# A change to a kernel

A Trainium2 kernel in Tile for eight cores. Each change is traced through the code before it is run; then its result is given, and at the end why.

## The reference

~~~python
import jax, jax.numpy as jnp
from jax import lax
import numpy as np
D_MODEL = 1024
BATCH = 1
SEQ = 256
DEPTH = 2
CHUNK = 64
D_MIX = D_MODEL
POOL_WINDOWS = (2, 4, 8, 16)
N_POOL_GROUPS = len(POOL_WINDOWS)
D_POOL = D_MIX // 4
POOL_GC = D_POOL // N_POOL_GROUPS
D_SGU = D_MIX // 2
SGU_HEADS = 4
SGU_HD = D_SGU // SGU_HEADS
SGU_BLOCK = 128
D_CONV = D_MIX - D_POOL - D_SGU
CONV_W = 3
D_IN = D_POOL + 2 * D_SGU + 3 * D_CONV
SPLITS = (D_POOL, D_POOL + D_SGU, D_POOL + 2 * D_SGU, D_POOL + 2 * D_SGU + D_CONV, D_POOL + 2 * D_SGU + 2 * D_CONV)
D_FF = (7 * D_MODEL) // 2
N_EXPERTS = 8
TOP_K = 2
N_DENSE = (DEPTH + 1) // 2
N_MOE = DEPTH // 2
EPS = 1e-6
kernel_name = "hybrid_pool_sgu_shortconv_moe"
def rmsnorm(x, g):
    xf = x.astype(jnp.float32)
    y = xf * lax.rsqrt(jnp.mean(xf * xf, axis=-1, keepdims=True) + EPS)
    return (y * g.astype(jnp.float32)).astype(x.dtype)
def layernorm(x, g, b):
    xf = x.astype(jnp.float32)
    mu = jnp.mean(xf, axis=-1, keepdims=True)
    var = jnp.mean(jnp.square(xf - mu), axis=-1, keepdims=True)
    y = (xf - mu) * lax.rsqrt(var + EPS)
    return (y * g.astype(jnp.float32) + b.astype(jnp.float32)).astype(x.dtype)
def swiglu(h, w_gate, w_up, w_down):
    return (jax.nn.silu(h @ w_gate) * (h @ w_up)) @ w_down
def pool_mixer(a, pool_w, pool_scale):
    bsz, seq, _ = a.shape
    af = a.astype(jnp.float32).reshape(bsz, seq, N_POOL_GROUPS, POOL_GC)
    cs = jnp.cumsum(af, axis=1)
    pos = jnp.arange(seq)
    outs = []
    for g, w in enumerate(POOL_WINDOWS):
        c = cs[:, :, g]
        c_prev = jnp.pad(c, ((0, 0), (w, 0), (0, 0)))[:, :seq]
        count = jnp.minimum(pos + 1, w).astype(jnp.float32)[None, :, None]
        outs.append((c - c_prev) / count - af[:, :, g])
    d = jnp.stack(outs, axis=2).astype(a.dtype)
    y = jnp.einsum("bsgc,gcd->bsgd", d, pool_w)
    return y.reshape(bsz, seq, D_POOL) * pool_scale
def sgu_mixer(u, v, ln_g, ln_b, w_s, b_s):
    bsz, seq, _ = u.shape
    n_blk = seq // SGU_BLOCK
    vn = layernorm(v, ln_g, ln_b).reshape(bsz, n_blk, SGU_BLOCK, SGU_HEADS, SGU_HD)
    cid = jnp.arange(SGU_BLOCK) // CHUNK
    mask = (cid[:, None] >= cid[None, :]).astype(w_s.dtype)
    mixed = jnp.einsum("hij,bnjhc->bnihc", w_s * mask, vn) + b_s.T[None, None, :, :, None]
    return u * mixed.reshape(bsz, seq, D_SGU)
def short_conv_mixer(gb, gc, xc, conv_w):
    z = gc * xc
    zc = lax.conv_general_dilated(
        z, conv_w[:, None, :], window_strides=(1,), padding=[(CONV_W - 1, 0)],
        dimension_numbers=("NWC", "WIO", "NWC"), feature_group_count=D_CONV)
    return gb * zc
def token_mixer(h, w_in, pool_w, pool_scale, sgu_ln_g, sgu_ln_b, sgu_w, sgu_b, conv_w, group_g, w_out):
    p = h @ w_in
    a, u, v, gb, gc, xc = jnp.split(p, list(SPLITS), axis=-1)
    y_a = pool_mixer(a, pool_w, pool_scale)
    y_b = sgu_mixer(u, v, sgu_ln_g, sgu_ln_b, sgu_w, sgu_b)
    y_c = short_conv_mixer(gb, gc, xc, conv_w)
    y = jnp.concatenate([
        rmsnorm(y_a, group_g[:D_POOL]),
        rmsnorm(y_b, group_g[D_POOL:D_POOL + D_SGU]),
        rmsnorm(y_c, group_g[D_POOL + D_SGU:]),
    ], axis=-1)
    return y @ w_out
def moe_ffn(h, router_w, router_b, w_gate, w_up, w_down):
    bsz, seq, d = h.shape
    t = h.reshape(bsz * seq, d)
    logits = t.astype(jnp.float32) @ router_w.astype(jnp.float32) + router_b.astype(jnp.float32)
    top_v, top_i = lax.top_k(logits, TOP_K)
    gates = jax.nn.softmax(top_v, axis=-1)
    combine = jnp.sum(jax.nn.one_hot(top_i, N_EXPERTS, dtype=jnp.float32) * gates[..., None], axis=1)
    out = jnp.zeros((bsz * seq, d), jnp.float32)
    for e in range(N_EXPERTS):
        y_e = swiglu(t, w_gate[e], w_up[e], w_down[e])
        out = out + combine[:, e:e + 1] * y_e.astype(jnp.float32)
    return out.astype(h.dtype).reshape(bsz, seq, d)
def setup_float32(seed: int = 0) -> dict:
    key = jax.random.key(0)
    ks = jax.random.split(key, 24)
    def nrm(k, shape, scale):
        return jax.random.normal(k, shape, jnp.float32) * scale
    return {
        "x": nrm(ks[0], (BATCH, SEQ, D_MODEL), 1.0),
        "norm1_g": 1.0 + nrm(ks[1], (DEPTH, D_MODEL), 0.05),
        "w_in": nrm(ks[2], (DEPTH, D_MODEL, D_IN), D_MODEL ** -0.5),
        "pool_w": nrm(ks[3], (DEPTH, N_POOL_GROUPS, POOL_GC, POOL_GC), POOL_GC ** -0.5),
        "pool_scale": 1.0 + nrm(ks[4], (DEPTH, D_POOL), 0.1),
        "sgu_ln_g": 1.0 + nrm(ks[5], (DEPTH, D_SGU), 0.05),
        "sgu_ln_b": nrm(ks[6], (DEPTH, D_SGU), 0.02),
        "sgu_w": nrm(ks[7], (DEPTH, SGU_HEADS, SGU_BLOCK, SGU_BLOCK), SGU_BLOCK ** -0.5),
        "sgu_b": 1.0 + nrm(ks[8], (DEPTH, SGU_HEADS, SGU_BLOCK), 0.05),
        "conv_w": nrm(ks[9], (DEPTH, CONV_W, D_CONV), CONV_W ** -0.5),
        "group_g": 1.0 + nrm(ks[10], (DEPTH, D_MIX), 0.05),
        "w_out": nrm(ks[11], (DEPTH, D_MIX, D_MODEL), D_MIX ** -0.5),
        "norm2_g": 1.0 + nrm(ks[12], (DEPTH, D_MODEL), 0.05),
        "ffn_w_gate": nrm(ks[13], (N_DENSE, D_MODEL, D_FF), D_MODEL ** -0.5),
        "ffn_w_up": nrm(ks[14], (N_DENSE, D_MODEL, D_FF), D_MODEL ** -0.5),
        "ffn_w_down": nrm(ks[15], (N_DENSE, D_FF, D_MODEL), D_FF ** -0.5),
        "router_w": nrm(ks[16], (N_MOE, D_MODEL, N_EXPERTS), D_MODEL ** -0.5),
        "router_b": nrm(ks[17], (N_MOE, N_EXPERTS), 0.01),
        "moe_w_gate": nrm(ks[18], (N_MOE, N_EXPERTS, D_MODEL, D_FF), D_MODEL ** -0.5),
        "moe_w_up": nrm(ks[19], (N_MOE, N_EXPERTS, D_MODEL, D_FF), D_MODEL ** -0.5),
        "moe_w_down": nrm(ks[20], (N_MOE, N_EXPERTS, D_FF, D_MODEL), D_FF ** -0.5),
        "final_g": 1.0 + nrm(ks[21], (D_MODEL,), 0.05),
    }
def reference_float32(x, norm1_g, w_in, pool_w, pool_scale, sgu_ln_g, sgu_ln_b, sgu_w, sgu_b, conv_w,
              group_g, w_out, norm2_g, ffn_w_gate, ffn_w_up, ffn_w_down, router_w, router_b,
              moe_w_gate, moe_w_up, moe_w_down, final_g):
    for l in range(DEPTH):
        h = rmsnorm(x, norm1_g[l])
        x = x + token_mixer(h, w_in[l], pool_w[l], pool_scale[l], sgu_ln_g[l], sgu_ln_b[l],
                            sgu_w[l], sgu_b[l], conv_w[l], group_g[l], w_out[l])
        h = rmsnorm(x, norm2_g[l])
        j = l // 2
        if l % 2 == 0:
            x = x + swiglu(h, ffn_w_gate[j], ffn_w_up[j], ffn_w_down[j])
        else:
            x = x + moe_ffn(h, router_w[j], router_b[j], moe_w_gate[j], moe_w_up[j], moe_w_down[j])
    return rmsnorm(x, final_g)
_drawn_inputs = setup_float32
def setup_float32(seed=0):
    import zlib
    import numpy as np
    out = dict(_drawn_inputs(seed))
    spreads = {}
    factors = {'sgu_ln_b': 3.386, 'router_b': 4.577}
    for name, (base, spread) in spreads.items():
        noise = np.random.default_rng([zlib.crc32(name.encode()), seed]).standard_normal(out[name].shape)
        drawn = base * np.exp(spread * noise) if base else spread * noise
        out[name] = __import__('jax').numpy.asarray(drawn.astype(out[name].dtype))
    for name, factor in factors.items():
        out[name] = (out[name] * factor).astype(out[name].dtype)
    return out
def setup_inputs():
    return {k: jnp.asarray(v).astype(jnp.bfloat16) for k, v in setup_float32(0).items()}
def reference(**inputs):
    out = reference_float32(**{k: v.astype(jnp.float32) for k, v in inputs.items()})
    return jax.tree.map(lambda v: v.astype(jnp.bfloat16), out)
~~~

## The kernel

This version passes the check below. Parts that the changes do not touch are left out, as marked.

~~~python
import contextlib
import numpy as np
import ml_dtypes
import concourse.bass as bass
from concourse import mybir
G = [list(range(8))]
BF = mybir.dt.bfloat16
F32 = mybir.dt.float32
U32 = mybir.dt.uint32
AF = mybir.ActivationFunctionType
OP = mybir.AluOpType
EPS = 1e-6
CAP = 88
DEPTH = 3
DEEP = 6
OVERFLOW = True
C8 = ("core_a", "core_b", "hbm")
C4 = ("core_a", "core_b")
def input_shard_spec():
    return {
        "pool_w": (None, C4, None, "hbm"),
        "pool_scale": (None, C8),
# ... lines 23 to 38 left out
def _tables():
    bf = ml_dtypes.bfloat16
    ident = np.eye(128, dtype=np.float32)
    ustrict = np.triu(np.ones((128, 128), np.float32), 1)
    ones = np.ones((128, 128), np.float32)
# ... lines 44 to 55 left out
    iota = np.tile(np.arange(CAP, dtype=np.float32)[None], (128, 1))
# ... lines 57 to 68 left out
def kernel(tc, ins, outs):
# ... lines 70 to 75 left out
    NCH = 7
    FC = 512
    NCB = 644 + CAP
    NR = (256 + CAP - 1) // CAP - 1
    state = {"bulk": [], "depth": DEPTH}
    def bulk(o, s):
        d = nc.sync.dma_start(out=o, in_=s)
        if len(state["bulk"]) >= state["depth"]:
            tc.add_manual_dep(d.ins, state["bulk"][-state["depth"]].ins.name,
                              mybir.DependencyInfo(mybir.DependencyClass.Sync, mybir.DependencyReason.DATA),
                              reason="pace")
        state["bulk"].append(d)
    with contextlib.ExitStack() as es:
        P = es.enter_context(tc.sbuf_pool(name="persist", bufs=1))
        PS = es.enter_context(tc.psum_pool(name="pps", bufs=1))
        cnt = [0]
        def ps(shape, dt=F32, tag="ps"):
            cnt[0] += 1
            return PS.tile(shape, dt, name=f"ps{cnt[0]}", tag=tag, bufs=4)
        def pt_(shape, dt, name):
            return P.tile(shape, dt, name=name)
        wg = [pt_([128, 8, FC], BF, f"wg{i}") for i in range(5)]
        wu = [pt_([128, 8, FC], BF, f"wu{i}") for i in range(5)]
# ... lines 99 to 101 left out
        wd = [pt_([128, 4, 1024], BF, f"wd{i}") for i in range(6)]
        def load_chunk(i, gu=True, dn=True):
            for (t, src) in ((wg[i], "moe_w_gate"), (wu[i], "moe_w_up")) if gu else ():
                v = ins[src][0, 0].rearrange("(k p) f -> p k f", p=128)
                for k in range(0, 8, 2):
                    bulk(t[:, k:k + 2, :], v[:, k:k + 2, i * FC:(i + 1) * FC])
            if not dn:
                return
            v = ins["moe_w_down"][0, 0].rearrange("(k p) f -> p k f", p=128)
            for k in range(4):
                bulk(wd[i][:, k:k + 1, :], v[:, i * 4 + k:i * 4 + k + 1, :])
        def carve(t, off, shape):
            n = int(np.prod(shape[1:]))
            v = t[:].rearrange("p a b -> p (a b)")[0:shape[0], off:off + n]
            if len(shape) == 3:
                v = v.rearrange("p (a b) -> p a b", a=shape[1])
            return v
        cb = pt_([128, 128], BF, "cb")
        cx = pt_([128, NCB - 128], BF, "cx")
        ident, ustrict, ones, ind3 = cb[:, 0:128], cx[:, 0:128], cx[:, 128:256], cx[:, 256:259]
        fi = pt_([128, 256 + CAP], F32, "fi")
        ind24, ind8, iota = fi[:, 0:128], fi[:, 128:256], fi[:, 256:256 + CAP]
        identf = pt_([128, 128], F32, "identf")
        bandt = pt_([128, 514], BF, "bandt")
        band = bandt[:, 0:512].rearrange("p (t i) -> p t i", t=2)
        pidt = pt_([128, 1], F32, "pidt")
        fgb = pt_([128, 128], BF, "fgb")
        rbb = pt_([128, 8], BF, "rbb")
        rw = pt_([128, 8], BF, "rw")
        icol = pt_([128, 1], BF, "icol")
        epst = pt_([128, 1], F32, "epst")
        warm = pt_([128, 1], F32, "warm")
        bufA = pt_([128, 8, 256], BF, "bufA")
        bufB = pt_([128, 8, 256], BF, "bufB")
        po = pt_([128, 8, 2, 128], BF, "po")
        lgr = pt_([128, 8, 2, 9], F32, "lgr")
        finss = pt_([128, 8, 2], F32, "finss")
        x3tok = pt_([128, 2, 128], F32, "x3tok")
        x3p = pt_([128, 256], F32, "x3p")
        R4 = "p r (t f) -> p r t f"
        yag = [bufA[:], bufA[:]]
        far = bufA[:]
        mo_recv = bufA[:].rearrange(R4, t=2)
        ob = bufA[:].rearrange("p r f -> p (r f)").rearrange("p (t d) -> p t d", t=2)
        xag = [bufB[:], bufB[:]]
        htok = bufB[:].rearrange(R4, t=2)
        fin = bufB[:].rearrange(R4, t=2)
        fs = po[:].rearrange("p r t f -> p r (t f)")
        pre = tc.sbuf_pool(name="pre", bufs=1)
        S = pre.__enter__()
        def sb(shape, dt, name, tag=None):
            return S.tile(shape, dt, name=name, tag=tag or name)
        W = [carve(wg[4], 0, [128, 8, 320]), carve(wd[4], 0, [128, 8, 320])]
        wo = [carve(wg[4], 2560, [128, 8, 128]), carve(wd[4], 2560, [128, 8, 128])]
        xt = carve(wu[4], 0, [128, 2, 1024])
        xT0 = carve(wu[4], 2048, [128, 8, 256])
        ffw = wgu5[:].rearrange("p a k f -> p (a k f)").rearrange("p (k f) -> p k f", k=8)
        fd = carve(wd[5], 0, [128, 4, 1024])
        rows = sb([40, 128], BF, "rows")
        nc.vector.memset(rows[:], 0.0)
        rowsg = sb([8, 128], BF, "rowsg")
        def load_win(l):
            w = ins["w_in"][l].rearrange("(k p) c -> p k c", p=128)
            nc.sync.dma_start(out=W[l][:, :, 160:224], in_=w[:, :, bass.ds(pid * 64 + 768, 64)])
            nc.sync.dma_start(out=W[l][:, :, 224:288], in_=w[:, :, bass.ds((pid // 2) * 64, 64)])
            nc.sync.dma_start(out=W[l][:, :, 96:128], in_=w[:, :, bass.ds(pid * 32 + 1536, 32)])
            nc.sync.dma_start(out=W[l][:, :, 128:160], in_=w[:, :, bass.ds(pid * 32 + 1792, 32)])
            nc.sync.dma_start(out=W[l][:, :, 64:96], in_=w[:, :, bass.ds(pid * 32 + 1280, 32)])
            nc.sync.dma_start(out=W[l][:, :, 0:64], in_=w[:, :, bass.ds(pid * 64 + 256, 64)])
        def load_wo(l):
            w = ins["w_out"][l]
            nc.sync.dma_start(out=wo[l][0:64, :, :], in_=w[256:768, :].rearrange("(r p) c -> p r c", p=64))
            nc.sync.dma_start(out=wo[l][64:96, :, :], in_=w[0:256, :].rearrange("(r p) c -> p r c", p=32))
            nc.sync.dma_start(out=wo[l][96:128, :, :], in_=w[768:1024, :].rearrange("(r p) c -> p r c", p=32))
# ... lines 176 to 200 left out
        load_wo(0)
        vg = ins["ffn_w_gate"][0].rearrange("(k p) f -> p k f", p=128)
        vu = ins["ffn_w_up"][0].rearrange("(k p) f -> p k f", p=128)
        for k in range(0, 8, 2):
            bulk(ffw[:, k:k + 2, 0:448], vg[:, k:k + 2, :])
            bulk(ffw[:, k:k + 2, 512:896], vu[:, k:k + 2, 0:384])
        bulk(ffw[:, :, 448:512], vu[:, :, 384:448])
        for k in range(3):
            bulk(fd[:, k, :], ins["ffn_w_down"][0, k * 128:(k + 1) * 128, :])
        bulk(fd[0:64, 3, :], ins["ffn_w_down"][0, 384:448, :])
        load_win(1)
        load_wo(1)
        nc.gpsimd.dma_start(out=fgb[:], in_=ins["final_g"][:].partition_broadcast(128))
        nc.gpsimd.dma_start(out=rbb[:], in_=ins["router_b"][0].partition_broadcast(128))
        nc.gpsimd.dma_start(out=rw[:], in_=ins["router_w"][0])
        for i in range(4):
            load_chunk(i)
        vst = [sb([128, 8, 2, 6], F32, f"vst{l}") for l in range(2)]
        yss = [sb([24, 256], F32, f"yss{l}") for l in range(2)]
        xss = [sb([8, 256], F32, f"xss{i}") for i in range(2)]
        nc.vector.memset(icol[:], 1.0 / 1024)
        nc.vector.memset(epst[:], EPS)
        es.callback(lambda: coll.__exit__(None, None, None))
        shared = [t[:] for t in vst + yss + xss + [bufA, bufB, lgr, finss]]
        coll = tc.collective(replica_groups=G, shared_outs=shared, sems=16)
        cc = coll.__enter__()
        semi = iter(cc.sems)
        def bcast(dst, src, pat, kind="repeat"):
            s = next(semi)
            inc = cc.remote_dma_broadcast_einops(dst, src, remote_sem=s, **{kind: pat})
            cc.wait_inc(s, inc, acquire=[dst])
        def dep(a, b):
            tc.add_manual_dep(a.ins, b.ins.name, mybir.DependencyInfo(mybir.DependencyClass.NoSync, mybir.DependencyReason.SCHED_ONLY), reason="table order")
        def in_order(mark):
            last = {}
            for i in nc.cur_bb.bb.instructions[mark:]:
                if i.engine not in (mybir.EngineType.PE, mybir.EngineType.DVE, mybir.EngineType.Activation):
                    continue
                if i.engine in last:
                    tc.add_manual_dep(i, last[i.engine].name, mybir.DependencyInfo(mybir.DependencyClass.NoSync, mybir.DependencyReason.SCHED_ONLY), reason="program order")
                last[i.engine] = i
        tab = {"use": [], "ld": None}
        def A(*a, **k):
            i = nc.scalar.activation(*a, **k)
            if tab["ld"] is not None:
                dep(i, tab["ld"])
            tab["use"].append(i)
            return i
        def table(name):
            ld = nc.scalar.preload_act_table_set(name)
            for u in tab["use"]:
                dep(ld, u)
            tab["use"] = []
            tab["ld"] = ld
        RSQ = "abs_reciprocal_sqrt_and_small"
        SILU = "silu_and_others"
        table(RSQ)
        def rsqrt(dst, src):
            return A(dst, src, AF.Abs_reciprocal_sqrt, bias=epst[0:src.shape[0], 0:1])
        def scratch():
            cnt[0] += 1
            return ps([128, 256], tag="pd")
        kw = [None]
        def keepwarm(n, src, lhs=None):
            for _ in range(n):
                m = nc.tensor.matmul(kw[0][:, 0:src.shape[-1]], cb[0:src.shape[0], 0:128] if lhs is None else lhs, src, start=True, stop=True)
            return m
# ... lines 268 to 292 left out
        def square(t):
            nc.scalar.activation(junk, xt[:, t, :], AF.Square, scale=1.0 / 32, accum_out=ss0[:, t:t + 1])
# ... lines 295 to 307 left out
        def norm0():
            for t in range(2):
                nc.vector.tensor_scalar(out=dg[:, t, :], in0=ident, scalar1=r0[:, t:t + 1], scalar2=None, op0=OP.mult)
            nc.vector.tensor_tensor(out=ms0[:], in0=r0[:], in1=r0[:], op=OP.mult)
            return r0, ms0, rb0
        def between0():
            pb0 = ps([128, 256])
            for t in range(2):
                nc.tensor.matmul(pb0[:, t * 128:(t + 1) * 128], onesf[:], dg[:, t, :], start=True, stop=True)
            nc.vector.tensor_copy(rb0[:], pb0[:])
            ptr = ps([128, 40], BF)
            nc.tensor.transpose(ptr[:], rows[:], ident[0:40, 0:40])
            nc.vector.tensor_copy(cols[:], ptr[:])
            nc.gpsimd.tensor_tensor(out=dgw[64:96, :, :], in0=ident[64:96, 64:96].unsqueeze(1).broadcast_to([32, 6, 32]), in1=cols[64:96, 15:21].unsqueeze(2).broadcast_to([32, 6, 32]), op=OP.mult)
        WT = []
        def prep(l):
            pt = ps([128, 128], BF)
            nc.tensor.transpose(pt[:], sguw[:, l, :], ident)
            wt = sb([128, 128], BF, f"wt{l}")
            nc.vector.memset(wt[64:128, 0:64], 0.0)
            nc.scalar.copy(wt[0:64, :], pt[0:64, :])
            nc.scalar.copy(wt[64:128, 64:128], pt[64:128, 64:128])
            WT.append(wt)
        def mixer(l, xT, norm, xres, feed=None, between=None):
            pav_ = ps([128, 2, 128], tag="pd")
            pav = [pav_[:, t, :] for t in range(2)]
            def av(k):
                for t in range(2):
                    nc.tensor.matmul(pav[t], xT[:, k, t * 128:(t + 1) * 128], W[l][:, k, 160:288], start=(k == 0 and t == 0), stop=(k == 7 and t == 1))
# ... lines 337 to 353 left out
            pT1 = ps([128, 256], tag="pd")
            pT2 = ps([128, 256], tag="pd")
# ... lines 356 to 413 left out
            yT = sb([128, 256], BF, f"yT{l}", tag="yT")
# ... lines 415 to 434 left out
        def gather_x(i, xn, gcol):
            xb = sb([128, 256], BF, f"xb{i}", tag="xb")
            nc.vector.tensor_scalar(out=xb[:], in0=xn[:], scalar1=gcol, scalar2=None, op0=OP.mult)
            bcast(xag[i], xb[:], "R p f -> S p R f")
            sq = sb([128, 256], BF, f"sq{i}", tag="sq")
            nc.scalar.activation(sq[:], xn[:], AF.Square)
            xs = sb([128, 256], F32, f"xs{i}")
            nc.scalar.copy(xs[:], xn[:])
            p1 = ps([1, 256])
            nc.tensor.matmul(p1[:], ones[:, 0:1], sq[:], start=True, stop=True)
            s1 = sb([1, 256], F32, f"s1{i}", tag="row")
            nc.vector.tensor_copy(s1[:], p1[:])
            bcast(xss[i][:], s1[:], "R p f -> S (R p) f")
            keepwarm(13, xb[:])
            def norm():
                rt = mt = None
                if i == 1:
                    pmt = ps([128, 2])
                    for t in range(2):
                        pm_i = nc.tensor.matmul(pmt[:, t:t + 1], xss[1][:, t * 128:(t + 1) * 128], ind8[0:8, 0:1], start=True, stop=True)
                    rt = sb([128, 2], F32, "rt2")
                    rsqrt(rt[:], pmt[:])
                    mt = sb([128, 2], F32, "ms2")
                    nc.vector.tensor_tensor(out=mt[:], in0=rt[:], in1=rt[:], op=OP.mult)
                pb = ps([128, 256])
                pb_i = nc.tensor.matmul(pb[:], ind8[0:8, :], xss[i][:], start=True, stop=True)
                if i == 1:
                    dep(pb_i, pm_i)
                rb = sb([128, 256], F32, f"rb{i}", tag="rb")
                rsqrt(rb[:], pb[:])
                return rt, mt, rb
            return norm, xs
        x1 = mixer(0, xT0, norm0, xres, feed, between0)
        load_chunk(4, dn=False)
        norm1, x1s = gather_x(0, x1, gs[0])
        act = sb([128, 4, 256], BF, "act")
        pdn = [ps([128, 2, 256], tag="pd") for m in range(4)]
        def ffn_down(f):
            n = 128 if f < 3 else 64
            for m in range(8):
                nc.tensor.matmul(pdn[m // 2][:, m % 2, :], fd[0:n, f, m * 128:(m + 1) * 128], act[0:n, f, :], start=(f == 0 and m % 2 == 0), stop=(f == 3 and m % 2 == 1))
        for f in range(4):
            n = 128 if f < 3 else 64
            pg = ps([128, 256])
            for k in range(8):
                lhs = ffw[:, k, f * 128:f * 128 + 128]
                nc.tensor.matmul(pg[:], lhs, xag[0][:, k, :], start=(k == 0), stop=(k == 7))
            if f == 0:
                _, _, rb1 = norm1()
                table(SILU)
            if f < 3:
                pu = ps([128, 256])
                for k in range(8):
                    nc.tensor.matmul(pu[:], ffw[:, k, 512 + f * 128:640 + f * 128], xag[0][:, k, :], start=(k == 0), stop=(k == 7))
                u_in, r_in = pu[:], rb1[:]
            else:
                u_in, r_in = pg[64:128, :], rb1[64:128, :]
            tg = sb([128, 256], F32, f"tg{f}", tag=f"t{1 + f % 2}")
            nc.vector.tensor_tensor(out=tg[0:n, :], in0=pg[0:n, :], in1=rb1[0:n, :], op=OP.mult)
            A(tg[0:n, :], tg[0:n, :], AF.Silu)
            tu = sb([128, 256], F32, f"tu{f}", tag=f"t{3 + f % 2}")
            nc.vector.tensor_tensor(out=tu[0:n, :], in0=u_in, in1=r_in, op=OP.mult)
            nc.vector.tensor_tensor(out=act[0:n, f, :], in0=tg[0:n, :], in1=tu[0:n, :], op=OP.mult)
            if f > 0:
                ffn_down(f - 1)
        ffn_down(3)
        for m in range(4):
            if m % 2 == 0:
                nc.vector.tensor_copy(fs[:, 2 * m:2 * m + 2, :], pdn[m][:])
            else:
                nc.scalar.copy(fs[:, 2 * m:2 * m + 2, :], pdn[m][:])
        bcast(far, fs, "R p S f -> S p R f", kind="rearrange")
        state["depth"] = DEEP
        load_chunk(5)
        table(RSQ)
        kw[0] = scratch()
        keepwarm(8, fs[:, 7, :])
        prep(1)
        psum_r = ps([128, 256])
        nc.tensor.matmul(psum_r[:], identf[:], x1s[:], start=True, stop=False)
        for r in range(8):
            nc.tensor.matmul(psum_r[:], ident, far[:, r, :], start=False, stop=(r == 7))
        norm2, x2s = gather_x(1, psum_r, gs[2])
        x3 = mixer(1, xag[1], norm2, x2s)
        load_chunk(4, gu=False)
        xb = sb([128, 256], BF, "xb3", tag="xb")
        nc.vector.tensor_scalar(out=xb[:], in0=x3[:], scalar1=gs[1], scalar2=None, op0=OP.mult)
        sq = sb([128, 256], BF, "sq3", tag="sq")
        nc.scalar.activation(sq[:], x3[:], AF.Square)
        pl = ps([128, 2, 9])
        pt = ps([128, 2, 128], BF)
        for t in range(2):
            nc.tensor.matmul(pl[:, t, 0:8], xb[:, t * 128:(t + 1) * 128], rw[:], start=True, stop=True)
        for t in range(2):
            nc.tensor.matmul(pl[:, t, 8:9], sq[:, t * 128:(t + 1) * 128], icol[:], start=True, stop=True)
        for t in range(2):
            nc.tensor.transpose(pt[:, t, :], xb[:, t * 128:(t + 1) * 128], ident)
# ... lines 532 to 538 left out
        in_order(mark)
        def pf(shape, name, dt=F32):
            return pt_(shape, dt, name)
        lsum = pf([128, 2, 9], "lsum")
# ... lines 543 to 548 left out
        mi = pf([128, 2, 8], "mi", U32)
# ... lines 550 to 553 left out
        sel = pf([128, 2, 2], "sel")
        nc.vector.tensor_scalar(out=sel[:], in0=mi[:, :, 0:2], scalar1=pidt[:], scalar2=None, op0=OP.is_equal)
        mkb = pf([128, 2], "mkb", BF)
        nc.vector.tensor_tensor(out=mkb[:], in0=sel[:, :, 0], in1=sel[:, :, 1], op=OP.add)
        ppos = ps([128, 3])
        nc.tensor.matmul(ppos[:, 0:1], ustrict, mkb[:, 0:1], start=True, stop=True)
        nc.tensor.matmul(ppos[:, 1:2], ones, mkb[:, 0:1], start=True, stop=False)
        nc.tensor.matmul(ppos[:, 1:2], ustrict, mkb[:, 1:2], start=False, stop=True)
        nc.tensor.matmul(ppos[:, 2:3], ones, mkb[:, 0:1], start=True, stop=False)
        nc.tensor.matmul(ppos[:, 2:3], ones, mkb[:, 1:2], start=False, stop=True)
        mr = pf([128, 2], "mr")
        nc.vector.tensor_tensor(out=mr[:], in0=mkb[:], in1=rt[:], op=OP.mult)
        pos = pf([128, 3], "pos")
        nc.vector.tensor_copy(pos[:], ppos[:])
        gate = pf([128, 2, 2], "gate")
        wt_ = pf([128, 2], "wt_")
        cnti = pf([128, 1], "cnti", mybir.dt.int32)
        def gates(after):
            for j in range(2):
                dep(nc.vector.tensor_tensor(out=gate[:, :, j], in0=m8[:, :, j], in1=m8[:, :, 1 - j], op=OP.subtract), after)
            A(gate[:], gate[:], AF.Tanh, scale=0.5)
            nc.vector.tensor_scalar(out=gate[:], in0=gate[:], scalar1=0.5, scalar2=0.5, op0=OP.mult, op1=OP.add)
            nc.vector.tensor_tensor(out=gate[:], in0=gate[:], in1=sel[:], op=OP.mult)
            nc.vector.tensor_tensor(out=wt_[:], in0=gate[:, :, 0], in1=gate[:, :, 1], op=OP.add)
            dep(nc.vector.tensor_copy(cnti[:], pos[:, 2:3]), after)
            px = ps([128, 2, 128], tag="pd")
            for t in range(2):
                nc.tensor.transpose(px[:, t, :], x3p[:, t * 128:(t + 1) * 128], identf[:])
            nc.scalar.copy(x3tok[:], px[:])
        pre.__exit__(None, None, None)
        L = es.enter_context(tc.sbuf_pool(name="late", bufs=1, reuse_waits="tile"))
        wg.append(L.tile([128, 8, FC], BF, name="wg6"))
        wu.append(L.tile([128, 8, FC], BF, name="wu6"))
        wd.append(L.tile([128, 4, 1024], BF, name="wd6"))
        load_chunk(6)
        M = L
        def moe_round(first):
            ssel = M.tile([128, 2, CAP], BF, name="ssel", bufs=1)
            swt = M.tile([128, 2, CAP], BF, name="swt", bufs=1)
            for t in range(2):
                ss_i = nc.vector.tensor_scalar(out=ssel[:, t, :], in0=iota, scalar1=pos[:, t:t + 1], scalar2=mr[:, t:t + 1], op0=OP.is_equal, op1=OP.mult)
            hsel = M.tile([128, 8, CAP], BF, name="hsel", bufs=1)
            for q in range(2):
                pgt = ps([128, 4, CAP], tag="pd")
                for kk in range(4):
                    for t in range(2):
                        nc.tensor.matmul(pgt[:, kk, :], htok[:, q * 4 + kk, t, :], ssel[:, t, :], start=(t == 0), stop=(t == 1))
                if q == 0:
                    nc.vector.tensor_copy(hsel[:, 0:4, :], pgt[:])
                else:
                    nc.scalar.copy(hsel[:, 4:8, :], pgt[:])
            if first:
                gates(ss_i)
            for t in range(2):
                nc.vector.tensor_scalar(out=swt[:, t, :], in0=iota, scalar1=pos[:, t:t + 1], scalar2=wt_[:, t:t + 1], op0=OP.is_equal, op1=OP.mult)
            swT = M.tile([CAP, 2, 128], BF, name="swT", bufs=1)
            py = []
            acts = {}
            def down(i):
                for f, m in ([(f, m) for f in range(4) for m in range(8)] if i < NCH - 1 else
                             [(f, h * 4 + m) for h in range(2) for f in range(4) for m in range(4)]):
                    if True:
                        nc.tensor.matmul(py[m // 4][:, m % 4, :], wd[i][:, f, m * 128:(m + 1) * 128], acts[i][:, f, :],
                                         start=(i == 0 and f == 0 and m % 4 == 0), stop=(i == NCH - 1 and f == 3 and m % 4 == 3))
            for i in range(NCH):
                pg = ps([128, 4, CAP])
                pu = ps([128, 4, CAP])
                for f in range(4):
                    for k in range(8):
                        nc.tensor.matmul(pg[:, f, :], wg[i][:, k, f * 128:(f + 1) * 128], hsel[:, k, :], start=(k == 0), stop=(k == 7))
                for f in range(4):
                    for k in range(8):
                        nc.tensor.matmul(pu[:, f, :], wu[i][:, k, f * 128:(f + 1) * 128], hsel[:, k, :], start=(k == 0), stop=(k == 7))
                sg = M.tile([128, 4, CAP], BF, name="sg", bufs=2)
                A(sg[:], pg[:], AF.Silu)
                a = M.tile([128, 4, CAP], BF, name="a", bufs=2)
                for hh in range(2):
                    nc.vector.tensor_tensor(out=a[:, hh * 2:hh * 2 + 2, :], in0=sg[:, hh * 2:hh * 2 + 2, :], in1=pu[:, hh * 2:hh * 2 + 2, :], op=OP.mult)
                acts[i] = a
                if i == 0:
                    pst = ps([CAP, 2, 128], BF, tag="pd")
                    for t in range(2):
                        nc.tensor.transpose(pst[:, t, :], swt[:, t, :], ident)
                    nc.vector.tensor_copy(swT[:], pst[:])
                    py += [ps([128, 4, CAP], tag="pd") for h in range(2)]
                if i > 0:
                    down(i - 1)
            down(NCH - 1)
            yT_ = M.tile([128, 8, CAP], BF, name="yT_", bufs=1)
            nc.vector.tensor_copy(yT_[:, 0:4, :], py[0][:])
            nc.scalar.copy(yT_[:, 4:8, :], py[1][:])
            yb = M.tile([CAP, 1024], BF, name="yb", bufs=1)
            for h in range(2):
                pyt = ps([CAP, 512], BF, tag="pd")
                for m in range(4):
                    nc.tensor.transpose(pyt[:, m * 128:(m + 1) * 128], yT_[:, h * 4 + m, :], ident)
                if h == 0:
                    nc.vector.tensor_copy(yb[:, 0:512], pyt[:])
                else:
                    nc.scalar.copy(yb[:, 512:1024], pyt[:])
            for h in range(2):
                for t in range(2):
                    pc = ps([128, 4, 128])
                    nc.tensor.matmul(pc[:].rearrange("p a b -> p (a b)"), swT[:, t, :], yb[:, h * 512:(h + 1) * 512], start=True, stop=True)
                    dst = po[:, h * 4:(h + 1) * 4, t, :]
                    if not first:
                        nc.vector.tensor_tensor(out=dst, in0=dst, in1=pc[:], op=OP.add)
                    elif t == 0:
                        nc.vector.tensor_copy(dst, pc[:])
                    else:
                        nc.scalar.copy(dst, pc[:])
        moe_round(True)
        if OVERFLOW:
            count = nc.values_load(cnti[0:1, 0:1], min_val=0, max_val=256)
            with tc.If(count > CAP):
                with tc.For_i(0, NR):
                    nc.vector.tensor_scalar(out=pos[:, 0:2], in0=pos[:, 0:2], scalar1=-float(CAP), scalar2=None, op0=OP.add)
                    moe_round(False)
        tab["use"], tab["ld"] = [nc.scalar.copy(warm[:], po[:, 7, 1, 0:1])], None
        table(RSQ)
        bcast(mo_recv, po[:], "R p S t f -> S p R t f", kind="rearrange")
        pr = ps([128, 256])
        for r in range(8):
            nc.tensor.matmul(pr[:], ident, mo_recv[:, r, :, :].rearrange("p t f -> p (t f)"), start=(r == 0), stop=(r == 7))
        x4 = M.tile([128, 2, 128], F32, name="x4")
        nc.vector.tensor_tensor(out=x4[:].rearrange("p t f -> p (t f)"), in0=pr[:], in1=x3tok[:].rearrange("p t f -> p (t f)"), op=OP.add)
        x4g = M.tile([128, 2, 128], BF, name="x4g")
        nc.vector.tensor_tensor(out=x4g[:], in0=x4[:], in1=fgb[:].unsqueeze(1).broadcast_to([128, 2, 128]), op=OP.mult)
        bcast(fin, x4g[:], "R p t f -> S p R t f")
        ss4 = M.tile([128, 2], F32, name="ss4")
        j4 = M.tile([128, 2, 128], F32, name="j4")
        for t in range(2):
            nc.scalar.activation(j4[:, t, :], x4[:, t, :], AF.Square, scale=1.0 / 32, accum_out=ss4[:, t:t + 1])
        bcast(finss[:], ss4[:], "R p t -> S p R t")
        fs_ = M.tile([128, 2], F32, name="fs_")
        nc.vector.tensor_reduce(out=fs_[:], in_=finss[:].rearrange("p r t -> p t r"), axis=mybir.AxisListType.X, op=OP.add)
        rsqrt(fs_[:], fs_[:])
        obv = [ob[:, t, :].rearrange("p (r f) -> p r f", r=8) for t in range(2)]
        nc.vector.tensor_scalar(out=obv[0], in0=fin[:, :, 0, :], scalar1=fs_[:, 0:1], scalar2=None, op0=OP.mult)
        nc.scalar.activation(obv[1][:, 0:5, :], fin[:, 0:5, 1, :], AF.Copy, scale=fs_[:, 1:2])
        nc.vector.tensor_scalar(out=obv[1][:, 5:8, :], in0=fin[:, 5:8, 1, :], scalar1=fs_[:, 1:2], scalar2=None, op0=OP.mult)
        for t in range(2):
            (nc.sync if t == 0 else nc.scalar).dma_start(out=out[0, t * 128:(t + 1) * 128, :], in_=ob[:, t, :])
~~~

## The check

Each version is built for the chip and then run in the instruction-level simulator with its race detector on. The run must end, and the outputs must be finite and agree with the reference within bounds. A version can fail by a data race, a semaphore race, a deadlock, NaN or inf, wrong values, a read of memory that it has not written, or a refusal by the build. The simulator fills memory that was never written with NaN and refuses most reads of bytes that still belong to an earlier tile. Tile gives a tile its slot at its first write; tiles of one tag take their slots in the order in which the code first writes them, while other ready work may be reordered; a deadlock over slots is found when the kernel is built.

## Change 1, to the kernel above

~~~diff
--- before.py
+++ after.py
@@ -132,20 +132,20 @@
         epst = pt_([128, 1], F32, "epst")
         warm = pt_([128, 1], F32, "warm")
         bufA = pt_([128, 8, 256], BF, "bufA")
-        bufB = pt_([128, 8, 256], BF, "bufB")
+        bufB = pt_([128, 8, 260], BF, "bufB")
+        yrv = pt_([CAP, 8, 128], BF, "yrv")
         po = pt_([128, 8, 2, 128], BF, "po")
         lgr = pt_([128, 8, 2, 9], F32, "lgr")
-        finss = pt_([128, 8, 2], F32, "finss")
-        x3tok = pt_([128, 2, 128], F32, "x3tok")
         x3p = pt_([128, 256], F32, "x3p")
         R4 = "p r (t f) -> p r t f"
         yag = [bufA[:], bufA[:]]
         far = bufA[:]
         mo_recv = bufA[:].rearrange(R4, t=2)
         ob = bufA[:].rearrange("p r f -> p (r f)").rearrange("p (t d) -> p t d", t=2)
-        xag = [bufB[:], bufB[:]]
-        htok = bufB[:].rearrange(R4, t=2)
-        fin = bufB[:].rearrange(R4, t=2)
+        xag = [bufB[:, :, 0:256], bufB[:, :, 0:256]]
+        htok = bufB[:, :, 0:256].rearrange(R4, t=2)
+        fin = bufB[:, :, 0:256].rearrange(R4, t=2)
+        finss = bufB[:, :, 256:260].bitcast(F32)
         fs = po[:].rearrange("p r t f -> p r (t f)")
         pre = tc.sbuf_pool(name="pre", bufs=1)
         S = pre.__enter__()
@@ -221,7 +221,7 @@
         nc.vector.memset(icol[:], 1.0 / 1024)
         nc.vector.memset(epst[:], EPS)
         es.callback(lambda: coll.__exit__(None, None, None))
-        shared = [t[:] for t in vst + yss + xss + [bufA, bufB, lgr, finss]]
+        shared = [t[:] for t in vst + yss + xss + [bufA, bufB, yrv, lgr]]
         coll = tc.collective(replica_groups=G, shared_outs=shared, sems=16)
         cc = coll.__enter__()
         semi = iter(cc.sems)
@@ -465,6 +465,7 @@
                 return rt, mt, rb
             return norm, xs
         x1 = mixer(0, xT0, norm0, xres, feed, between0)
+        state["depth"] = DEEP
         load_chunk(4, dn=False)
         norm1, x1s = gather_x(0, x1, gs[0])
         act = sb([128, 4, 256], BF, "act")
@@ -504,7 +505,6 @@
             else:
                 nc.scalar.copy(fs[:, 2 * m:2 * m + 2, :], pdn[m][:])
         bcast(far, fs, "R p S f -> S p R f", kind="rearrange")
-        state["depth"] = DEEP
         load_chunk(5)
         table(RSQ)
         kw[0] = scratch()
@@ -573,13 +573,28 @@
                 dep(nc.vector.tensor_tensor(out=gate[:, :, j], in0=m8[:, :, j], in1=m8[:, :, 1 - j], op=OP.subtract), after)
             A(gate[:], gate[:], AF.Tanh, scale=0.5)
             nc.vector.tensor_scalar(out=gate[:], in0=gate[:], scalar1=0.5, scalar2=0.5, op0=OP.mult, op1=OP.add)
+            dep(nc.vector.tensor_copy(cnti[:], pos[:, 2:3]), after)
+            mif = pf([128, 2, 2], "mif")
+            dep(nc.vector.tensor_copy(mif[:], mi[:, :, 0:2]), after)
+            oh = pf([128, 2, 2, 8], "oh")
+            ohw = pf([128, 2, 2, 8], "ohw")
+            for j in range(2):
+                for t in range(2):
+                    nc.vector.tensor_scalar(out=oh[:, j, t, :], in0=iota[:, 0:8], scalar1=mif[:, t, j:j + 1], scalar2=None, op0=OP.is_equal)
+                    nc.vector.tensor_scalar(out=ohw[:, j, t, :], in0=oh[:, j, t, :], scalar1=gate[:, t, j:j + 1], scalar2=None, op0=OP.mult)
+            mk8 = pf([128, 2, 8], "mk8", BF)
+            nc.vector.tensor_tensor(out=mk8[:], in0=oh[:, 0], in1=oh[:, 1], op=OP.add)
+            nc.vector.tensor_tensor(out=wt8[:], in0=ohw[:, 0], in1=ohw[:, 1], op=OP.add)
+            pp8 = ps([128, 2, 8])
+            nc.tensor.matmul(pp8[:, 0, :], ustrict, mk8[:, 0, :], start=True, stop=True)
+            nc.tensor.matmul(pp8[:, 1, :], ones, mk8[:, 0, :], start=True, stop=False)
+            nc.tensor.matmul(pp8[:, 1, :], ustrict, mk8[:, 1, :], start=False, stop=True)
+            nc.vector.tensor_copy(pos8[:], pp8[:])
             nc.vector.tensor_tensor(out=gate[:], in0=gate[:], in1=sel[:], op=OP.mult)
             nc.vector.tensor_tensor(out=wt_[:], in0=gate[:, :, 0], in1=gate[:, :, 1], op=OP.add)
-            dep(nc.vector.tensor_copy(cnti[:], pos[:, 2:3]), after)
-            px = ps([128, 2, 128], tag="pd")
-            for t in range(2):
-                nc.tensor.transpose(px[:, t, :], x3p[:, t * 128:(t + 1) * 128], identf[:])
-            nc.scalar.copy(x3tok[:], px[:])
+        pos8 = pf([128, 2, 8], "pos8")
+        wt8 = pf([128, 2, 8], "wt8")
+        nc.gpsimd.memset(po[:], 0.0)
         pre.__exit__(None, None, None)
         L = es.enter_context(tc.sbuf_pool(name="late", bufs=1, reuse_waits="tile"))
         wg.append(L.tile([128, 8, FC], BF, name="wg6"))
@@ -587,14 +602,15 @@
         wd.append(L.tile([128, 4, 1024], BF, name="wd6"))
         load_chunk(6)
         M = L
-        def moe_round(first):
-            ssel = M.tile([128, 2, CAP], BF, name="ssel", bufs=1)
-            swt = M.tile([128, 2, CAP], BF, name="swt", bufs=1)
+        last_sg = [None]
+        sw8T = M.tile([CAP, 8, 2, 128], BF, name="sw8T")
+        def select(tag, after=None):
+            ssel = M.tile([128, 2, CAP], BF, name="ssel" + tag, tag="ssel", bufs=1)
             for t in range(2):
                 ss_i = nc.vector.tensor_scalar(out=ssel[:, t, :], in0=iota, scalar1=pos[:, t:t + 1], scalar2=mr[:, t:t + 1], op0=OP.is_equal, op1=OP.mult)
-            hsel = M.tile([128, 8, CAP], BF, name="hsel", bufs=1)
+            hsel = M.tile([128, 8, CAP], BF, name="hsel" + tag, bufs=1)
             for q in range(2):
-                pgt = ps([128, 4, CAP], tag="pd")
+                pgt = ps([128, 4, CAP])
                 for kk in range(4):
                     for t in range(2):
                         nc.tensor.matmul(pgt[:, kk, :], htok[:, q * 4 + kk, t, :], ssel[:, t, :], start=(t == 0), stop=(t == 1))
@@ -602,91 +618,122 @@
                     nc.vector.tensor_copy(hsel[:, 0:4, :], pgt[:])
                 else:
                     nc.scalar.copy(hsel[:, 4:8, :], pgt[:])
-            if first:
-                gates(ss_i)
-            for t in range(2):
-                nc.vector.tensor_scalar(out=swt[:, t, :], in0=iota, scalar1=pos[:, t:t + 1], scalar2=wt_[:, t:t + 1], op0=OP.is_equal, op1=OP.mult)
-            swT = M.tile([CAP, 2, 128], BF, name="swT", bufs=1)
-            py = []
-            acts = {}
-            def down(i):
-                for f, m in ([(f, m) for f in range(4) for m in range(8)] if i < NCH - 1 else
-                             [(f, h * 4 + m) for h in range(2) for f in range(4) for m in range(4)]):
-                    if True:
-                        nc.tensor.matmul(py[m // 4][:, m % 4, :], wd[i][:, f, m * 128:(m + 1) * 128], acts[i][:, f, :],
-                                         start=(i == 0 and f == 0 and m % 4 == 0), stop=(i == NCH - 1 and f == 3 and m % 4 == 3))
-            for i in range(NCH):
-                pg = ps([128, 4, CAP])
-                pu = ps([128, 4, CAP])
-                for f in range(4):
-                    for k in range(8):
-                        nc.tensor.matmul(pg[:, f, :], wg[i][:, k, f * 128:(f + 1) * 128], hsel[:, k, :], start=(k == 0), stop=(k == 7))
-                for f in range(4):
-                    for k in range(8):
-                        nc.tensor.matmul(pu[:, f, :], wu[i][:, k, f * 128:(f + 1) * 128], hsel[:, k, :], start=(k == 0), stop=(k == 7))
-                sg = M.tile([128, 4, CAP], BF, name="sg", bufs=2)
-                A(sg[:], pg[:], AF.Silu)
-                a = M.tile([128, 4, CAP], BF, name="a", bufs=2)
-                for hh in range(2):
-                    nc.vector.tensor_tensor(out=a[:, hh * 2:hh * 2 + 2, :], in0=sg[:, hh * 2:hh * 2 + 2, :], in1=pu[:, hh * 2:hh * 2 + 2, :], op=OP.mult)
-                acts[i] = a
-                if i == 0:
-                    pst = ps([CAP, 2, 128], BF, tag="pd")
-                    for t in range(2):
-                        nc.tensor.transpose(pst[:, t, :], swt[:, t, :], ident)
-                    nc.vector.tensor_copy(swT[:], pst[:])
-                    py += [ps([128, 4, CAP], tag="pd") for h in range(2)]
-                if i > 0:
-                    down(i - 1)
-            down(NCH - 1)
-            yT_ = M.tile([128, 8, CAP], BF, name="yT_", bufs=1)
+            if after is not None:
+                after(ss_i)
+            return hsel
+        def hidden(i, hsel):
+            pg = ps([128, 4, CAP])
+            pu = ps([128, 4, CAP])
+            for f in range(4):
+                for k in range(8):
+                    nc.tensor.matmul(pg[:, f, :], wg[i][:, k, f * 128:(f + 1) * 128], hsel[:, k, :], start=(k == 0), stop=(k == 7))
+            for f in range(4):
+                for k in range(8):
+                    nc.tensor.matmul(pu[:, f, :], wu[i][:, k, f * 128:(f + 1) * 128], hsel[:, k, :], start=(k == 0), stop=(k == 7))
+            sg = M.tile([128, 4, CAP], BF, name="sg", bufs=2)
+            last_sg[0] = A(sg[:], pg[:], AF.Silu)
+            a = M.tile([128, 4, CAP], BF, name="a", bufs=2)
+            for hh in range(2):
+                nc.vector.tensor_tensor(out=a[:, hh * 2:hh * 2 + 2, :], in0=sg[:, hh * 2:hh * 2 + 2, :], in1=pu[:, hh * 2:hh * 2 + 2, :], op=OP.mult)
+            return a
+        def down(i, a, py, first, last):
+            for f in range(4):
+                for m in range(8):
+                    nc.tensor.matmul(py[m // 4][:, m % 4, :], wd[i][:, f, m * 128:(m + 1) * 128], a[:, f, :],
+                                     start=(first and f == 0 and m % 4 == 0), stop=(last and f == 3 and m % 4 == 3))
+        def y_copy(tag, py):
+            yT_ = M.tile([128, 8, CAP], BF, name="yT" + tag, bufs=1)
             nc.vector.tensor_copy(yT_[:, 0:4, :], py[0][:])
             nc.scalar.copy(yT_[:, 4:8, :], py[1][:])
-            yb = M.tile([CAP, 1024], BF, name="yb", bufs=1)
+            return yT_
+        def combine_weights(e):
+            swt = M.tile([128, 2, CAP], BF, name="swt", bufs=2)
+            for t in range(2):
+                nc.vector.tensor_scalar(out=swt[:, t, :], in0=iota, scalar1=pos8[:, t, e:e + 1], scalar2=wt8[:, t, e:e + 1], op0=OP.is_equal, op1=OP.mult)
+            pst = ps([CAP, 2, 128], BF)
+            for t in range(2):
+                nc.tensor.transpose(pst[:, t, :], swt[:, t, :], ident)
+            nc.scalar.copy(sw8T[:, e], pst[:])
+        hsel = select("", gates)
+        py = None
+        acts = {}
+        for i in range(NCH - 1):
+            acts[i] = hidden(i, hsel)
+            if i == 0:
+                py = [ps([128, 4, CAP], tag="pd") for h in range(2)]
+            else:
+                down(i - 1, acts[i - 1], py, i == 1, False)
+            if 1 <= i <= 4:
+                combine_weights(2 * i - 2)
+                combine_weights(2 * i - 1)
+        down(NCH - 2, acts[NCH - 2], py, False, True)
+        yT_ = y_copy("", py)
+        def overflow_round():
+            nc.vector.tensor_scalar(out=pos[:, 0:2], in0=pos[:, 0:2], scalar1=-float(CAP), scalar2=None, op0=OP.add)
+            hso = select("o")
+            swt = M.tile([128, 2, CAP], BF, name="swto", tag="swt", bufs=2)
+            for t in range(2):
+                nc.vector.tensor_scalar(out=swt[:, t, :], in0=iota, scalar1=pos[:, t:t + 1], scalar2=wt_[:, t:t + 1], op0=OP.is_equal, op1=OP.mult)
+            pst = ps([CAP, 2, 128], BF)
+            for t in range(2):
+                nc.tensor.transpose(pst[:, t, :], swt[:, t, :], ident)
+            swT = M.tile([CAP, 2, 128], BF, name="swT", bufs=1)
+            nc.vector.tensor_copy(swT[:], pst[:])
+            pyo = [ps([128, 4, CAP], tag="pd") for h in range(2)]
+            for i in range(NCH):
+                down(i, hidden(i, hso), pyo, i == 0, i == NCH - 1)
+            yTo = y_copy("o", pyo)
+            ybo = M.tile([CAP, 1024], BF, name="ybo", tag="yb", bufs=1)
             for h in range(2):
-                pyt = ps([CAP, 512], BF, tag="pd")
+                pyt = ps([CAP, 512], BF)
                 for m in range(4):
-                    nc.tensor.transpose(pyt[:, m * 128:(m + 1) * 128], yT_[:, h * 4 + m, :], ident)
-                if h == 0:
-                    nc.vector.tensor_copy(yb[:, 0:512], pyt[:])
-                else:
-                    nc.scalar.copy(yb[:, 512:1024], pyt[:])
+                    nc.tensor.transpose(pyt[:, m * 128:(m + 1) * 128], yTo[:, h * 4 + m, :], ident)
+                nc.scalar.copy(ybo[:, h * 512:(h + 1) * 512], pyt[:])
             for h in range(2):
                 for t in range(2):
                     pc = ps([128, 4, 128])
-                    nc.tensor.matmul(pc[:].rearrange("p a b -> p (a b)"), swT[:, t, :], yb[:, h * 512:(h + 1) * 512], start=True, stop=True)
+                    nc.tensor.matmul(pc[:].rearrange("p a b -> p (a b)"), swT[:, t, :], ybo[:, h * 512:(h + 1) * 512], start=True, stop=True)
                     dst = po[:, h * 4:(h + 1) * 4, t, :]
-                    if not first:
-                        nc.vector.tensor_tensor(out=dst, in0=dst, in1=pc[:], op=OP.add)
-                    elif t == 0:
-                        nc.vector.tensor_copy(dst, pc[:])
-                    else:
-                        nc.scalar.copy(dst, pc[:])
-        moe_round(True)
+                    nc.vector.tensor_tensor(out=dst, in0=dst, in1=pc[:], op=OP.add)
         if OVERFLOW:
             count = nc.values_load(cnti[0:1, 0:1], min_val=0, max_val=256)
             with tc.If(count > CAP):
                 with tc.For_i(0, NR):
-                    nc.vector.tensor_scalar(out=pos[:, 0:2], in0=pos[:, 0:2], scalar1=-float(CAP), scalar2=None, op0=OP.add)
-                    moe_round(False)
-        tab["use"], tab["ld"] = [nc.scalar.copy(warm[:], po[:, 7, 1, 0:1])], None
+                    overflow_round()
+        L6 = NCH - 1
+        a6 = hidden(L6, hsel)
+        po_src = po[:]
+        py2 = [ps([CAP, 512], tag="pd") for h in range(2)]
+        for h in range(2):
+            for m in range(4):
+                nc.tensor.matmul(py2[h][:, m * 128:(m + 1) * 128], yT_[:, h * 4 + m, :], ident, start=(m == 0), stop=False)
+        for f in range(4):
+            for h in range(2):
+                nc.tensor.matmul(py2[h][:], a6[:, f, :], wd[L6][:, f, h * 512:(h + 1) * 512], start=False, stop=(f == 3))
+        bcast(mo_recv, po_src, "R p S t f -> S p R t f", kind="rearrange")
+        tc.add_manual_dep(cc.last_trigger.ins, last_sg[0].ins.name, mybir.DependencyInfo(mybir.DependencyClass.Sync, mybir.DependencyReason.DATA), reason="after the weights")
+        yb = M.tile([CAP, 1024], BF, name="yb", bufs=1)
+        nc.vector.tensor_copy(yb[:, 0:512], py2[0][:])
+        cp_i = nc.scalar.copy(yb[:, 512:1024], py2[1][:])
+        bcast(yrv[:], yb[:].rearrange("p (S f) -> p S f", S=8), "R p S f -> S p R f", kind="rearrange")
+        tab["use"], tab["ld"] = [cp_i], None
         table(RSQ)
-        bcast(mo_recv, po[:], "R p S t f -> S p R t f", kind="rearrange")
-        pr = ps([128, 256])
+        px4 = ps([128, 2, 128])
+        for t in range(2):
+            nc.tensor.matmul(px4[:, t, :], x3p[:, t * 128:(t + 1) * 128], identf[:], start=(t == 0), stop=False)
         for r in range(8):
-            nc.tensor.matmul(pr[:], ident, mo_recv[:, r, :, :].rearrange("p t f -> p (t f)"), start=(r == 0), stop=(r == 7))
-        x4 = M.tile([128, 2, 128], F32, name="x4")
-        nc.vector.tensor_tensor(out=x4[:].rearrange("p t f -> p (t f)"), in0=pr[:], in1=x3tok[:].rearrange("p t f -> p (t f)"), op=OP.add)
-        x4g = M.tile([128, 2, 128], BF, name="x4g")
-        nc.vector.tensor_tensor(out=x4g[:], in0=x4[:], in1=fgb[:].unsqueeze(1).broadcast_to([128, 2, 128]), op=OP.mult)
-        bcast(fin, x4g[:], "R p t f -> S p R t f")
-        ss4 = M.tile([128, 2], F32, name="ss4")
+            nc.tensor.matmul(px4[:].rearrange("p t f -> p (t f)"), ident, mo_recv[:, r, :, :].rearrange("p t f -> p (t f)"), start=False, stop=False)
+        for t in range(2):
+            for e in range(8):
+                nc.tensor.matmul(px4[:, t, :], sw8T[:, e, t, :], yrv[:, e, :], start=False, stop=(t == 1 and e == 7))
+        x4g = M.tile([128, 260], BF, name="x4g")
         j4 = M.tile([128, 2, 128], F32, name="j4")
         for t in range(2):
-            nc.scalar.activation(j4[:, t, :], x4[:, t, :], AF.Square, scale=1.0 / 32, accum_out=ss4[:, t:t + 1])
-        bcast(finss[:], ss4[:], "R p t -> S p R t")
+            nc.scalar.activation(j4[:, t, :], px4[:, t, :], AF.Square, scale=1.0 / 32, accum_out=x4g[:, 256 + 2 * t:258 + 2 * t].bitcast(F32))
+        nc.vector.tensor_tensor(out=x4g[:, 0:256].rearrange("p (t f) -> p t f", t=2), in0=px4[:], in1=fgb[:].unsqueeze(1).broadcast_to([128, 2, 128]), op=OP.mult)
+        bcast(bufB[:].bitcast(U32), x4g[:].bitcast(U32), "R p f -> S p R f")
         fs_ = M.tile([128, 2], F32, name="fs_")
-        nc.vector.tensor_reduce(out=fs_[:], in_=finss[:].rearrange("p r t -> p t r"), axis=mybir.AxisListType.X, op=OP.add)
+        nc.vector.tensor_reduce(out=fs_[:], in_=finss.rearrange("p r t -> p t r"), axis=mybir.AxisListType.X, op=OP.add)
         rsqrt(fs_[:], fs_[:])
         obv = [ob[:, t, :].rearrange("p (r f) -> p r f", r=8) for t in range(2)]
         nc.vector.tensor_scalar(out=obv[0], in0=fin[:, :, 0, :], scalar1=fs_[:, 0:1], scalar2=None, op0=OP.mult)
~~~

### Trace

1. Hunks in order.
   - Persist tiles: `bufB` grows to `[128, 8, 260]`. `yrv` `[88, 8, 128]` is new. `finss` and `x3tok` go. `xag`, `htok` and `fin` become slices 0:256, and `finss` becomes columns 256:260 viewed as F32.
   - `shared` gains `yrv` and loses `finss`.
   - `DEEP` is set earlier.
   - `gates` gains `mif, oh, ohw, mk8, pp8` and writes `pos8, wt8`. The `x3tok` transposes go, and `po` gets a gpsimd memset.
   - `moe_round` is split into `select`, `hidden`, `down`, `y_copy`, `combine_weights` and `overflow_round`. Chunk 6 runs after the `If`.
   - The tail has `py2`, `yb`, the `yrv` broadcast, `px4` and one joint broadcast into `bufB`.

2. `bufB` layout. A row is 260*2 = 520 B, and columns 256:260 start at byte 512; both are multiples of 4. The view gives `finss` `[128, 8, 2]`. The U32 view gives destination `[128, 8, 130]` against source `[128, 130]`, matching `"R p f -> S p R f"`. Source columns 256:260 are filled by `accum_out=x4g[:, 256 + 2 * t:258 + 2 * t].bitcast(F32)`, one F32 at 256 and one at 258. Columns 0:256 come from the multiply with `fgb`. Every byte is written before sending.

3. Semaphores. The old tail took three from `semi` (`mo_recv`, `fin`, `finss`). The new tail takes `mo_recv`, `yrv` and `bufB`, also three, so the pool of 16 sees the same demand.

4. `DEEP` moved. `bulk` then makes each load wait for the sixth earlier one instead of the third. That only loosens pacing. The load of `wg[4]` still waits on readers of the `W[0]` carve through tile tracking, and `W[1]` sits in `wd[4]`, which `dn=False` skips.

5. `gates` arithmetic. `mif` holds the two indices as F32. `oh[:, j, t, :]` is the one-hot over 8, and `ohw` multiplies by `gate` before the in-place `gate*sel`; program order gives that write-after-read edge. `mk8` for expert e equals what core e has in `mkb`. `pp8[:, 0]` is the strict prefix, and `pp8[:, 1]` is ones on block 0 plus the strict prefix on block 1, as `ppos` has. The second `start=True` clears bits in the bank but not data, and group 0 is already complete (the Trainium skill's PSUM page). `pos8` and `wt8` are bound before `select("", gates)` runs.

6. Do `hsel` and `hselo` share one slot? If the default tag were the Python variable, both would be "hsel" with `bufs=1`, and `hidden(L6, hsel)` after the `If` would block it. `pt_` returns `P.tile(shape, dt, name=name)` with no variable and no tag, in a `bufs=1` pool, and dozens of those tiles live together; the name must serve as tag. So `hsel`/`hselo` and `yT`/`yTo` are separate. `ssel`/`sselo` share a tag, but `ssel` is dead after `pgt`. `ybo` and `yb` share a tag in sequence.

7. PSUM slots. Tag "ps" has 4: `pgt` twice, `pp8`, then `pg, pu` per chunk and one `pst` per combine, all short-lived. Tag "pd" has 4: `py` 2, freed by `y_copy` before the `If`; `pyo` 2 inside; `py2` 2 after. Combine trips: i=1 gives 0,1; i=2 gives 2,3; i=3 gives 4,5; i=4 gives 6,7, so all eight `sw8T` slices are written. No cycle appears.

8. Chunk counts. The main loop runs chunks 0..5. `down(i-1)` at i=1..5 covers 0..4, `start` at i==1, and then chunk 5 closes with last=True. `py2` adds `yT_` through `ident`: lhsT `[128, 88]`, rhs `[128, 128]`, out `[88, 128]`. m=0 starts and clears the bank bits, so m=1..3 overwrite their columns. Then `a6[:, f, :]` against `wd[6]` columns h*512.. adds over all 512, exactly one 2 KiB bank. Columns S*128+f of `yb` match destination core S.

9. `px4` bank. t=0 starts, and t=1 without start finds clear bits and overwrites. Then 8 `mo_recv` and 16 `sw8T` products add. `x3p.T @ identf` is the old transpose, now in an fp32 group like `psum_r`'s opening matmul. `sw8T[:, e, t, :]` has 88 rows, as does `yrv[:, e, :]`. ScalarE and VectorE both read this bank; Tile serialises two engines on one bank. The multiply takes one PSUM input, which is legal.

10. Values. Core e's slot s holds its token with position s, scaled by `mr`. Receivers select the same slot with `pos8`, weighted by `wt8`, which is zero for unrouted tokens. Positions of 88 or more match no iota value, and those tokens arrive through `po`: zero plus the overflow terms, using `wt_`. NR = 343//88-1 = 2, unchanged, and the loop covers all 7 chunks. Unfilled slots give zero activations, so `yrv` is finite.

11. Does the `po` memset overtake the earlier remote read of `fs`? `fs` is a view of `po`, so Tile sees the overlap and must place the gpsimd write after the broadcast's access. How far a broadcast's local completion is tracked is not printed. Partial evidence: `xb1` reuses the slot of `xb0`, also a broadcast source, though a later exchange lies between. This stays a modest risk.

12. Remote writes into buffers still in use. `bufA`: a peer sending `po` has received this core's `htok` part, made after `x3` and so after the `yag` reads. The added Sync edge holds the trigger behind `last_sg[0]`, which at that line is chunk 6's Silu, in the block after the `If`. `bufB`: a peer sends its final row only after receiving `yrv` from all cores. Each `yb` depends on `a6`, then `hsel`, then the local `htok` reads, and overflow reads of `htok` precede `po`. `yrv` has no earlier reader. No unordered overlap follows.

13. Deadlock between exchanges: each core triggers `mo_recv` from local work alone, before any wait on it, and `yrv` likewise needs no peer beyond that. Activation tables: `cp_i` needs `py2`, hence the last Silu, so `table(RSQ)` lands after it.

14. Space in bytes, persist. Weights: 40960+40960+16384+49152 = 147456 (taking `wgu5`, in a left-out line, as 2*8*512 bf16). Other printed tiles, rounded up to 32 B, about 20864; printed `pf` tiles about 832; left-out ones a few hundred. About 169.5 K.
    Late: 24576 + sw8T 4096 + ssel 352 + hsel 2816 + yT 2816 + sg, a 2816 + swt 704 + swT 512 + yb 2048 + x4g, j4, fs_ about 1600 = about 42.3 K.
    The sum is about 211.8 K against 208 KiB = 212992, so it fits with about 1 KiB left. The skill gives 208 KiB as approximate. `pre` must fit beside a persist pool 1472 B larger; its total cannot be formed from the printed lines, but the visible tiles are far below 43 K.

15. Weighing. No certain fault was found. Residual risks are the narrow space sum, the early `po` memset against the `fs` send, and the unprinted meaning of `cc.last_trigger`. The riskiest new access is the joint write into peers' `bufB` over `htok`; the wait inside `bcast(yrv[:], ...)`, whose data `px4` needs, closes it. The forecast is a pass.

Verdict before the run: it passes the check (chance of passing: 80 in 100).

### Result

The version passed the check.

## Why change 1 passed

A near version produced NaN or inf:

~~~text
concourse.bass_interp.WorkerFailure: Worker process crashed during simulation: 1 (exit code 1), 4 (exit code 1), 5 (exit code 1), 6 (exit code 1), 8 (exit code 1)
Worker 1 raised bass_rust.NonfiniteError: x4g_2622 has 1 nan elements, 0.0030048076923076925%
(The other workers' errors are in this exception's `raised`, and on stderr.)
~~~

From that version to this one:

~~~diff
--- before.py
+++ after.py
@@ -732,5 +732,5 @@
             nc.scalar.activation(j4[:, t, :], px4[:, t, :], AF.Square, scale=1.0 / 32, accum_out=x4g[:, 256 + 2 * t:258 + 2 * t].bitcast(F32))
         nc.vector.tensor_tensor(out=x4g[:, 0:256].rearrange("p (t f) -> p t f", t=2), in0=px4[:], in1=fgb[:].unsqueeze(1).broadcast_to([128, 2, 128]), op=OP.mult)
-        bcast(bufB[:], x4g[:], "R p f -> S p R f")
+        bcast(bufB[:].bitcast(U32), x4g[:].bitcast(U32), "R p f -> S p R f")
         fs_ = M.tile([128, 2], F32, name="fs_")
         nc.vector.tensor_reduce(out=fs_[:], in_=finss.rearrange("p r t -> p t r"), axis=mybir.AxisListType.X, op=OP.add)
~~~

The easiest place to break is the last broadcast, which carries two dtypes in one tile. `x4g` is declared BF, but its columns 256 to 259 hold two F32 sums of squares, written by `accum_out=x4g[:, 256 + 2 * t:258 + 2 * t].bitcast(F32)`. Read as BF, the low 16 bits of a finite F32 are arbitrary and can spell a NaN.

`bcast(bufB[:].bitcast(U32), x4g[:].bitcast(U32), "R p f -> S p R f")` reads them as integers, so the finite check has no float to judge. The receiver reads them back as F32 through `finss = bufB[:, :, 256:260].bitcast(F32)`.

The near version sent `bufB[:], x4g[:]` and stopped with "x4g_2622 has 1 nan elements, 0.0030048076923076925%". The tile has 128 * 260 = 33280 BF elements, and 1/33280 is that percentage, so the whole tile was judged as BF. Only the views differ, and this version's outputs are finite. A NaN in columns 0 to 255 or in a sum itself would reach them, so the NaN was the low half of a sound F32 sum. The rule comes from the message and the differing line. For the chip, the Trainium skill's DMA page makes plain copy a memcpy and makes casting depend on differing dtypes, which suggests that the BF send would move the same bytes (not run).

The overwrite of `htok` by this broadcast is held off by the `yrv` exchange: each peer's `px4` reads `yrv`, which needs this core's `yb`.

The trace in hindsight. The forecast was right. Steps 2 and 12 carry it: the bytes of `x4g` are all written, and the peers' `bufB` write follows the `yrv` exchange. Step 2 checked the U32 shapes but never asked why the view is U32, so it missed the one risk the near run shows.

Step 13 is false in "from local work alone": the trigger waits for `last_sg[0]`, whose Silu needs `hsel`, read from the gathered `htok`. The order is still acyclic.

The counts in steps 7, 8, 10 and 14 recount correctly. The pass settles step 14's space and step 6's slots for the build, since a deadlock over slots is found there, and step 11 in the simulator only. Step 5 rested on left-out `pidt`, step 12 on the left-out `htok` exchange, and step 14 on an assumed `wgu5` shape.

To carry over. When a change packs F32 values into a BF tile to save a broadcast, check that every access covering the packed bytes uses their true dtype or an integer view, since the simulator judges each BF half for NaN.
